# A change to a kernel

A Trainium2 kernel in raw Bass. Each change is traced through the code before it is run; then its result is given, and at the end why.

## The inputs

From the reference program:

~~~python
D_MODEL = 1024
BATCH = 1
SEQ = 128
DEPTH = 1
DEC_BATCH = 1
DEC_SEQ = 512
PAST_LEN = 128
GRID_W = 64
M_HEADS = 8
M_DK = 64
M_DV = 128
M_WIDTH = M_HEADS * M_DV
CHUNK = 64
A_HEADS = 16
KV_HEADS = 4
GROUP = A_HEADS // KV_HEADS
HEAD_DIM = 64
A_WIDTH = A_HEADS * HEAD_DIM
ROPE_THETA = 10000.0
Q_BLOCK = 128
D_FF = 2816
N_MOD = 9
EPS = 1e-6
MIX_SIZES = (M_HEADS * M_DK, M_HEADS * M_DK, M_WIDTH, M_WIDTH, 4 * M_HEADS,
             A_WIDTH, KV_HEADS * HEAD_DIM, KV_HEADS * HEAD_DIM, 2 * D_MODEL)
D_PROJ = sum(MIX_SIZES)
kernel_name = "hybrid_mlstm_gqa_flow_step"
_drawn_inputs = setup_inputs
def setup_inputs(seed: int = 0) -> dict:
    key = jax.random.key(seed)
    ks = jax.random.split(key, 24)
    nrm = jax.random.normal
    f_bias_base = jnp.stack([jnp.zeros((M_HEADS,)), jnp.linspace(3.0, 6.0, M_HEADS)])
    return {
        "x_prompt": nrm(ks[0], (BATCH, SEQ, D_MODEL), jnp.float32),
        "x_sample": nrm(ks[1], (DEC_BATCH, DEC_SEQ, D_MODEL), jnp.float32),
        "c": nrm(ks[2], (DEC_BATCH, D_MODEL), jnp.float32),
        "cache_k": nrm(ks[3], (DEC_BATCH, DEPTH, PAST_LEN, KV_HEADS, HEAD_DIM), jnp.float32),
        "cache_v": nrm(ks[4], (DEC_BATCH, DEPTH, PAST_LEN, KV_HEADS, HEAD_DIM), jnp.float32),
        "state_C": 0.5 * nrm(ks[5], (DEC_BATCH, DEPTH, 2, M_HEADS, M_DK, M_DV), jnp.float32),
        "state_n": 0.5 * nrm(ks[6], (DEC_BATCH, DEPTH, 2, M_HEADS, M_DK), jnp.float32),
        "state_m": 0.5 * nrm(ks[7], (DEC_BATCH, DEPTH, 2, M_HEADS), jnp.float32),
        "c_ctx": nrm(ks[8], (D_MODEL,), jnp.float32),
        "w_mod": 0.5 * D_MODEL ** -0.5 * nrm(ks[9], (DEPTH, D_MODEL, N_MOD * D_MODEL), jnp.float32),
        "b_mod": 0.02 * nrm(ks[10], (DEPTH, N_MOD * D_MODEL), jnp.float32),
        "norm_pre": 1.0 + 0.05 * nrm(ks[11], (DEPTH, 3, D_MODEL), jnp.float32),
        "norm_post": 1.0 + 0.05 * nrm(ks[12], (DEPTH, 3, D_MODEL), jnp.float32),
        "ffn_w_in": D_MODEL ** -0.5 * nrm(ks[13], (DEPTH, 2, D_MODEL, 2 * D_FF), jnp.float32),
        "ffn_w_out": D_FF ** -0.5 * nrm(ks[14], (DEPTH, 2, D_FF, D_MODEL), jnp.float32),
        "w_in_mix": D_MODEL ** -0.5 * nrm(ks[15], (DEPTH, D_MODEL, D_PROJ), jnp.float32),
        "mlstm_gate_bias": f_bias_base + 0.1 * nrm(ks[16], (DEPTH, 2, 2, M_HEADS), jnp.float32),
        "mlstm_norm": 1.0 + 0.05 * nrm(ks[17], (DEPTH, M_WIDTH), jnp.float32),
        "qk_norm": 1.0 + 0.05 * nrm(ks[18], (DEPTH, 2, HEAD_DIM), jnp.float32),
        "w_branch_m": M_WIDTH ** -0.5 * nrm(ks[19], (DEPTH, M_WIDTH, D_MODEL), jnp.float32),
        "w_branch_a": A_WIDTH ** -0.5 * nrm(ks[20], (DEPTH, A_WIDTH, D_MODEL), jnp.float32),
        "w_out": D_MODEL ** -0.5 * nrm(ks[21], (DEPTH, D_MODEL, D_MODEL), jnp.float32),
    }
def setup_inputs(seed=0):
    import zlib
    import numpy as np
    out = dict(_drawn_inputs(seed))
    spreads = {}
    factors = {'cache_k': 4.358,
     'cache_v': 3.71,
     'state_C': 4.986,
     'state_n': 8.0,
     'state_m': 8.0,
     'norm_post': 2.973,
     'mlstm_norm': 4.148}
    for name, (base, spread) in spreads.items():
        noise = np.random.default_rng([zlib.crc32(name.encode()), seed]).standard_normal(out[name].shape)
        drawn = base * np.exp(spread * noise) if base else spread * noise
        out[name] = __import__('jax').numpy.asarray(drawn.astype(out[name].dtype))
    for name, factor in factors.items():
        out[name] = (out[name] * factor).astype(out[name].dtype)
    return out
~~~

## The kernel

This version passes the check below. Parts that the changes do not touch are left out, as marked.

~~~python
from contextlib import ExitStack
import numpy as np
import concourse.bass as bass
from concourse import mybir
F32 = mybir.dt.float32
F32R = mybir.dt.float32r
ALU = mybir.AluOpType
ACT = mybir.ActivationFunctionType
AX = mybir.AxisListType
P = 128
D = 1024
KC = D // P
TP, TS = 128, 512
N = TP + TS
LAG = 3
BANK_A = 2
LN_EXP = "natural_log_exp_and_others"
NT = N // P
HALF = N // 2
DFF = 2816
NJ = DFF // P
PHASES = (8, 8, 6)
PAST = 128
H, DK, DV = 8, 64, 128
AH, KVH, HD = 16, 4, 64
GRID_W = 64
EPS = 1e-6
NMOD = 9
MOD_T = 4
MOD_W = MOD_T * P
MOD_FIRST = 2 * KC // MOD_T
MOD_LATER = NMOD * KC // MOD_T - MOD_FIRST
MOD_DVE = 2
MOD_K = ((0, 3), (3, 6), (6, 8))
RAWS = 4
GROUPS = ((0, slice(0, TP)), (1, slice(TP, N)))
L_GATE, L_MQ, L_MK, L_MV, L_AV, L_AK, L_AQ, L_MO, L_BM, L_BA, L_OUT, L_END = np.cumsum(
    [0, 1, 4, 4, 8, 2, 2, 8, 8, 16, 16, 8]).tolist()
FFN_TILES = 2 * NJ + KC * len(PHASES)
T_MIX = FFN_TILES
T_FFN1 = T_MIX + L_END
T_END = T_FFN1 + FFN_TILES
ROW_M, ROW_END = 2 + 2 * NT + 4 + 7, 2 + 2 * NT + 4 + 7 + 4 + 3
QK = L_MO - L_AK
NKC = L_AQ - L_AK
UNITS = NT * 4
HEADS = NT * AH
STATES = ((0, 0), (1, 0), (0, 1), (1, 4), (0, 2), (1, 3), (0, 3), (1, 2))
C_N = 6 * P + 2 * TS
R_N = H * P + 4 * P + P
V_PRE, V_POST, V_MN, V_CC, V_QG, V_KG, V_N = 72, 96, 120, 128, 144, 145, 146
class Tile:
    def __init__(self, c, i=0):
        self.c, self.i = c, i
        self.raw, self.slot = c % RAWS, c % 2
        self.n = 4 * i + c
        self.quad = i + c // 4
        self.pair = 2 * i + c // 2
    def plus(self, k):
        return Tile(self.c + k, self.i)
def build(nc, a):
    ctx = ExitStack()
    with ctx:
        def sem(name):
            return ctx.enter_context(nc.semaphore(name))
        def at(name, shape, dt, offset):
            return nc.alloc_sbuf_tensor_at(name, shape, dt, offset=offset)
        row = N * 4
        cur = [-(-nc.sbuf_base // 64) * 64]
        def place(name, shape, dt=F32):
            t = at(name, shape, dt, cur[0])
            cur[0] += -(-int(np.prod(shape[1:])) * 4 // 32) * 32
            return t
# ... lines 74 to 85 left out
        h_at = cur[0]
        h_hi = place("h_hi", [P, KC, N], F32R)
        h_lo = place("h_lo", [P, KC, N], F32R)
        raw = [place(f"raw{s}", [P, KC, P]) for s in range(RAWS)]
# ... lines 90 to 92 left out
        sb_at = cur[0]
        sb = [place(f"sb{s}", [P, N]) for s in range(2)]
        sq_at = cur[0]
        sq = [place(f"sq{s}", [P, N]) for s in range(2)]
# ... lines 97 to 157 left out
        psum = ctx.enter_context(nc.psum_tensor("psum", [P, 8, 512], F32))
        def half_out(slot, h):
            return psum[:, 2 * slot + h, 0:HALF]
        def qk(n):
            return ak[:, n, :] if n < NKC else aq[:, n - NKC, :]
        def both(slot):
            return psum[:, 2 * slot:2 * slot + 2, 0:HALF]
        def flat(slot):
            return psum[:, 2 * slot:2 * slot + 2, :].rearrange("p b n -> p (b n)")
        def halves(t):
            return t.rearrange("p (h n) -> p h n", h=2)
        def mod_out(n, bank=7):
            return psum[:, bank, n:n + P]
        ld_small, ld_row, ld_x = sem("ld_small"), sem("ld_row"), [sem(f"ld_x{c}") for c in range(NT)]
        raw_in = [sem(f"raw_in{s}") for s in range(RAWS)]
        raw_free = sem("raw_free")
        w_hi = sem("w_hi")
        tile_done = sem("tile_done")
        ev = [sem("ev0"), sem("ev1")]
        mod0_in = [sem(f"mod0_in{s}") for s in range(MOD_FIRST)]
        mod_in = [sem(f"mod_in{s}") for s in range(3)]
        mod0_mul, mod0_ev = sem("mod0_mul"), sem("mod0_ev")
        mod_mul, mod_done, mod_ev = sem("mod_mul"), sem("mod_done"), sem("mod_ev")
        mod_ready = sem("mod_ready")
        vec_t, v_ready, silc_ready = sem("vec_t"), sem("v_ready"), sem("silc_ready")
        post_ready, y_in = sem("post_ready"), sem("y_in")
        ysq_in, sq_sum, ystat_mm = sem("ysq_in"), sem("sq_sum"), sem("ystat_mm")
        x_t, x_ev = sem("x_t"), [sem("x_ev0"), sem("x_ev1")]
        sq_in, stat_mm = sem("sq_in"), sem("stat_mm")
        rb_ln, rb_ready = sem("rb_ln"), sem("rb_ready")
        pre_t, pre_h, pre_hi, h_rdy = sem("pre_t"), sem("pre_h"), sem("pre_hi"), sem("h_rdy")
        post_t, x_upd = sem("post_t"), sem("x_upd")
        g_hi_s, g_lo_s = sem("g_hi_s"), sem("g_lo_s")
        x_spill, x_back = sem("x_spill"), sem("x_back")
        tr_done, tr_ev = sem("tr_done"), sem("tr_ev")
        row_d, row_a, tok_t, tok_ev = sem("row_d"), sem("row_a"), sem("tok_t"), sem("tok_ev")
        st_in, kw_in, kv_done, st_upd = sem("st_in"), sem("kw_in"), sem("kv_done"), sem("st_upd")
        m_spread = sem("m_spread")
        front, e_min, e_exp, qw_in, s_in = (sem(n) for n in ("front", "e_min", "e_exp", "qw_in", "s_in"))
        nums, den_s, hm_in, ss_in, hm_sc, hm_t, hm_ev = (
            sem(n) for n in ("nums", "den_s", "hm_in", "ss_in", "hm_sc", "hm_t", "hm_ev"))
        ones_v, eps_in, dv = sem("ones_v"), sem("eps_in"), sem("dv")
        qk_st, qk_rb, qk_rs = sem("qk_st"), sem("qk_rb"), sem("qk_rs")
        rope, rope_out, rope_c, y_sum = sem("rope"), sem("rope_out"), sem("rope_c"), sem("y_sum")
        ak_sw = sem("ak_sw")
        ck_in, ck_t, ck_ev = sem("ck_in"), sem("ck_t"), sem("ck_ev")
        sc, nmx, aexp, rcp, p_nrm, atr, pta, ptb, pv, ha_ev = (sem(n) for n in (
            "sc", "nmx", "aexp", "rcp", "p_nrm", "atr", "pta", "ptb", "pv", "ha_ev"))
        mg, mg_hi, mg_lo = sem("mg"), sem("mg_hi"), sem("mg_lo")
        hah, hal, yh, yl = sem("hah"), sem("hal"), sem("yh"), sem("yl")
        ot, oe, out_st, misc_st = sem("ot"), [sem("oe0"), sem("oe1")], sem("out_st"), sem("misc_st")
        block = ctx.enter_context(nc.Block())
        @block.sync
        def _(sp):
            def load(t, src, nk=KC):
                sp.wait_ge(raw_free, t.n + 1)
                sp.dma_start(raw[t.raw][:, 0:nk, :].rearrange("p k c -> p (k c)"), src).then_inc(raw_in[t.raw], 16)
            def load_mod(n, part):
                lo, hi = MOD_K[part]
                if not (isinstance(n, int) and n == 0):
                    sp.wait_ge(mod_mul, 2 * (KC * (n - 1) + hi))
                src = pick(a["w_mod"][:, :, lo * MOD_W:hi * MOD_W], MOD_FIRST + n)
                sp.dma_start(mw[:, lo:hi, :].rearrange("p k c -> p (k c)"), src).then_inc(mod_in[part], 16)
            def pick(tiles, n):
                if isinstance(n, int):
                    return tiles[n]
                return tiles[bass.ds(n, 1)].rearrange("o p c -> p (o c)")
# ... lines 225 to 241 left out
                    def ahead(n, u):
                        if u == 0 and not (isinstance(n, int) and n in (0, MOD_LATER - 2)):
                            load_mod(n - 1, 2)
                        elif u >= 2:
                            load_mod(n, u - 2)
                    def load_in(i):
                        for u in range(4):
                            if not (isinstance(i, int) and f == 0 and p == 0 and i == 0):
                                load(Tile(base + u, i), pick(a["w_ffn_in"], f * 2 * NJ + 2 * j0 + 4 * i + u))
                            if f == 0 and p < 2:
                                ahead(it + i, u)
                    def load_out(i):
                        for u in range(4):
                            src = a["w_ffn_out"][:, :, j0 * P:(j0 + nj) * P]
                            load(Tile(base + u, i), pick(src, f * KC + 4 * i + u), nj)
                            if f == 0:
                                ahead(it + i, u)
# ... lines 259 to 280 left out
            def mix(lo, hi):
                for l in range(lo, hi):
                    load(Tile(T_MIX + l), a["w_mix"][l])
# ... lines 284 to 310 left out
            for hh in range(2):
                sp.dma_start(ak[hh * HD:(hh + 1) * HD, NKC:2 * NKC, :], ak[(1 - hh) * HD:(2 - hh) * HD, 0:NKC, :]).then_inc(ak_sw, 16)
            mix(L_AQ + 6, L_MO + 2)
            sp.wait_ge(ck_ev, 2)
            sp.dma_start(a["o_k"], ko[:, :]).then_inc(misc_st, 16)
# ... lines 316 to 319 left out
            sp.dma_start(x[:, :, :].rearrange("p k n -> p (k n)"), a["x_keep"]).then_inc(x_back, 16)
            mix(L_MO + 2, L_END)
            ffn(1, T_FFN1)
            for c in range(NT):
# ... lines 324 to 328 left out
        def _(pe):
# ... lines 330 to 343 left out
            def project_two(t0, t1, ready, first):
# ... lines 345 to 347 left out
                for step in range(KC + LAG):
                    if step < KC:
                        pe.wait_ge(ready, first + step + 1)
                    for t, k in ((t0, step), (t1, step - LAG)):
                        if not 0 <= k < KC:
                            continue
                        for h in range(2):
                            cols = slice(h * HALF, (h + 1) * HALF)
                            out = half_out(t.slot, h)
                            mm(out, whi[t.slot][:, k, :], h_hi[:, k, cols], start=(k == 0), stop=False)
                            mm(out, whi[t.slot][:, k, :], h_lo[:, k, cols], start=False, stop=False)
                            last = mm(out, wlo[t.slot][:, k, :], h_hi[:, k, cols], start=False, stop=(k == KC - 1))
                        if k == KC - 1:
                            last.then_inc(tile_done, 1)
            def modulate(s):
                pe.wait_ge(mod0_in[s], 16)
                for t in range(MOD_T):
                    out = mod_out(2 * (MOD_T * s + t)).rearrange("p (o g) -> p o g", g=2)
                    for k in range(KC):
                        both_c = silc[:, :, k].rearrange("p (o g) -> p o g", o=1).broadcast_to([P, P // 2, 2])
                        last = mm(out, mw0[s][:, k, t * P:(t + 1) * P], both_c, start=(k == 0), stop=(k == KC - 1))
                return last
            def sum_mod(n):
                pe.wait_ge(mod_mul, 2 * KC * (n + 1))
                pe.wait_ge(mod_ev, n + 1)
                sum_products(7).then_inc(mod_done, 1)
            def sum_products(bank):
                for t in range(MOD_T):
                    for g in range(2):
                        last = mm(mod_out(2 * t + g, bank), macc[:, g, t * P:(t + 1) * P], ones_d, start=True, stop=True)
                return last
            def stats_y(n):
                for part, src in enumerate((rb, sq[(KC - 1) % 2])):
                    if part == 0:
                        pe.wait_ge(sq_sum, (KC - 2) * (n + 1))
                    else:
                        pe.wait_ge(ysq_in, KC * (n + 1))
                    for h in range(2):
                        last = mm(half_out(2, h), ones_d, src[:, h * HALF:(h + 1) * HALF],
                                  start=(part == 0), stop=(part == 1))
                last.then_inc(ystat_mm, 1)
            def stats(n):
                for k in range(KC):
                    pe.wait_ge(sq_in, 8 * n + k + 1)
                    for h in range(2):
                        last = mm(half_out(2, h), ones_d, sq[k % 2][:, h * HALF:(h + 1) * HALF],
                                  start=(k == 0), stop=(k == KC - 1))
                    last.then_inc(stat_mm, 1)
# ... lines 396 to 407 left out
            def ffn(f, base):
                it, j0 = 0, 0
                for p, nj in enumerate(PHASES):
                    def tiles_in(i, lo=0):
                        for u in range(lo, 4):
                            project(Tile(base + u, i), KC, h_hi, h_lo)
                        if f == 0 and p < 2:
                            sum_mod(it + i)
                    if p == 0:
                        project_two(Tile(base), Tile(base + 1), h_rdy, 16 * f)
                        tiles_in(0, 2)
                        with pe.Fori(0, nj // 2 - 1) as i:
# ... lines 420 to 443 left out
            stats(1)
            def gemm(l, hi=h_hi, lo=h_lo, ready=None, first=0):
                project(Tile(T_MIX + l), KC, hi, lo, ready, first)
            def turn(jb):
                l = L_MK + jb if jb < 12 else L_AV + jb - 12
                t = Tile(T_MIX + l)
                pe.wait_ge(ev[t.slot], t.pair + 1)
                if jb >= 2:
                    pe.wait_ge(tr_ev, jb - 1)
                else:
                    pe.wait_ge(tok_ev, 2)
                src = mk[:, jb, :] if jb < 4 else sa[jb % 2][:, :]
                for c in range(NT):
                    last = tp(flat(2 + jb % 2)[:, c * P:(c + 1) * P], src[:, c * P:(c + 1) * P], ident)
                last.then_inc(tr_done, 1)
            def turn_gates():
# ... lines 460 to 470 left out
                last.then_inc(tok_t, 1)
            project_two(Tile(T_MIX), Tile(T_MIX + 1), h_rdy, KC)
            for l in range(2, L_AV):
                gemm(l)
                if l == L_MK:
                    turn_gates()
# ... lines 477 to 491 left out
            def spread_m(n):
                c, j = n // 4, n % 4
                tok = slice(c * P, (c + 1) * P)
                if n == 0:
                    pe.wait_ge(tok_ev, 2)
                else:
                    pe.wait_ge(e_min, n)
                bc = psum[:, 4, :].rearrange("p (d g t) -> p d g t", d=2, g=2)
                for hh in range(2):
                    last = mm(bc[:, :, hh, :], sel1[:, 2 * j + hh, :], nm[:, :, tok], start=True, stop=True)
                last.then_inc(m_spread, 1)
            def front_of(n):
                c, j = n // 4, n % 4
                tok = slice(c * P, (c + 1) * P)
                if n >= 1:
                    pe.wait_ge(s_in, n)
                if c > 0:
                    mm(psum[:, 5, P:3 * P].rearrange("p (d t) -> p d t", d=2), sel2[:, j, :], t1[:, :, tok],
                       start=True, stop=True)
                for hh in range(2):
                    half = slice(hh * DK, (hh + 1) * DK)
                    last = mm(psum[:, 5 + hh, 0:P], mk[half, j, tok], mq[half, j, tok], start=True, stop=True)
                last.then_inc(front, 1)
# ... lines 515 to 530 left out
            def turn_hm(n):
                pe.wait_ge(hm_sc, n + 1)
                if n >= 1:
                    pe.wait_ge(hm_ev, n)
                for hh in range(2):
                    last = tp(psum[:, 7, hh * P:(hh + 1) * P], hmt[:, n % 2, hh, :], ident)
                last.then_inc(hm_t, 1)
# ... lines 538 to 546 left out
            pe.wait_ge(hm_in, UNITS)
            gemm(L_AV)
            turn_hm(UNITS - 2)
            turn_hm(UNITS - 1)
            def qk_stats(n):
                t = Tile(T_MIX + L_AK + n)
                pe.wait_ge(ev[t.slot], t.pair + 1)
                if n >= 1:
                    pe.wait_ge(qk_rb, n)
                    pe.wait_ge(rope, n)
                for h in range(2):
                    mm(half_out(2, h), ones_h, sq[n % 2][:, h * HALF:(h + 1) * HALF], start=True, stop=True)
                mm(psum[:, 6, :], swap, qk(n)[:, TP:N], start=True, stop=True).then_inc(qk_st, 1)
            for l in range(L_AV, L_MO):
                if l > L_AV:
                    gemm(l)
                if l in (L_AV + 1, L_AV + 2):
                    turn(12 + l - 1 - L_AV)
# ... lines 565 to 597 left out
            def turn_p(k):
                c, s = k // AH, k % 2
                pe.wait_ge(p_nrm, k + 1)
                if k >= 2:
                    pe.wait_ge(ha_ev, k - 1)
                for b in range(1 if c == 0 else NT):
                    bank, o = (4 * s + 2, b) if b < BANK_A else (4 * s + 3, b - BANK_A)
                    last = tp(psum[:, bank, o * P:(o + 1) * P], sa[s][:, b * P:(b + 1) * P], ident)
                last.then_inc(atr, 1)
            def values(k):
                c, m, s = k // AH, k % AH // 2, k % 2
                pe.wait_ge(pta, k + 1)
                if c > 0:
                    pe.wait_ge(ptb, k + 1 - AH)
                tiles = [0] if c == 0 else list(range(1, NT + 1))
                for b, v in enumerate(tiles):
                    last = mm(psum[s * HD:(s + 1) * HD, 4 * s + 3, 3 * P:4 * P],
                              av[:, v, (m // 2) * HD:(m // 2 + 1) * HD], sb[s][:, b * P:(b + 1) * P],
                              start=(b == 0), stop=(b == len(tiles) - 1))
                last.then_inc(pv, 1)
            scores(0)
            for k in range(HEADS):
                if k + 1 < HEADS:
                    scores(k + 1)
                if k >= 1:
                    values(k - 1)
                turn_p(k)
            values(HEADS - 1)
            for l in range(L_MO, L_BM):
                if l == L_MO:
                    pe.wait_ge(ha_ev, HEADS)
                gemm(l)
            for m in range(KC):
                gemm(L_BM + 2 * m)
                gemm(L_BM + 2 * m + 1, m_hi, m_lo, mg_lo if m == 0 else None)
            for m in range(KC):
                gemm(L_BA + 2 * m)
                gemm(L_BA + 2 * m + 1, m_hi, m_lo, hal if m == 0 else None)
            for m in range(KC):
                gemm(L_OUT + m, h_hi, h_lo, yl if m == 0 else None)
            stats_y(1)
            stats(2)
            ffn(1, T_FFN1)
            stats_y(2)
            for k in range(KC):
                pe.wait_ge(x_upd, 2 * KC + k + 1)
                for c in range(NT - 1):
                    last = tp(flat(c)[:, k * P:(k + 1) * P], x[:, k, c * P:(c + 1) * P], ident)
            last.then_inc(ot, 1)
            pe.wait_ge(oe[0], 1)
            for k in range(KC):
                last = tp(flat(0)[:, k * P:(k + 1) * P], x[:, k, (NT - 1) * P:N], ident)
            last.then_inc(ot, 1)
        @block.scalar
        def _(act):
            fn, copy = act.activation, act.copy
            def split(t):
                act.wait_ge(raw_in[t.raw], 16 * (t.quad + 1))
                act.wait_ge(tile_done, t.n + 1)
                copy(whi[t.slot][:, :, :], raw[t.raw][:, :, :]).then_inc(w_hi, 1)
            def done(t):
                act.wait_ge(tile_done, t.n + 3)
            def inv_root(n):
                fn(halves(rb[:, :]), both(2), ACT.Ln, bias=epsc[:, 0:1]).then_inc(rb_ln, 1)
                act.wait_ge(rb_ln, n + 1)
                fn(rb[:, :], rb[:, :], ACT.Exp, scale=-0.5).then_inc(rb_ready, 1)
            def stats(n, ready):
                for k in range(KC):
                    ready(k)
                    if k >= 2:
                        act.wait_ge(stat_mm, 8 * n + k - 1)
                    fn(sq[k % 2][:, :], x[:, k, :], ACT.Square).then_inc(sq_in, 1)
                act.wait_ge(stat_mm, 8 * n + KC)
                inv_root(2 * n)
            def square_y(l, m, t):
                act.wait_ge(ev[t.slot], t.pair + 1)
                if m >= 2:
                    act.wait_ge(sq_sum, (KC - 2) * l + max(m - 2, 1))
                else:
                    act.wait_ge(stat_mm, KC * (l + 1))
                fn(sq[m % 2][:, :], y[:, m, :], ACT.Square).then_inc(ysq_in, 1)
                act.wait_ge(ysq_in, KC * l + m + 1)
                for g, cols in GROUPS:
                    last = fn(y[:, m, cols], y[:, m, cols], ACT.Copy, scale=post_s[:, l, m, g:g + 1])
                last.then_inc(y_in, 1)
            def root_y(l):
                act.wait_ge(ystat_mm, l + 1)
                inv_root(2 * l + 1)
            def normed(l):
                for k in range(KC):
                    act.wait_ge(pre_t, 8 * l + k + 1)
                    if k >= 2:
                        act.wait_ge(h_rdy, 8 * l + k - 1)
                    for g, cols in GROUPS:
                        last = fn(sb[k % 2][:, cols], sa[k % 2][:, cols], ACT.Identity,
                                  bias=mod[:, 3 * l * KC + k, g:g + 1], scale=pre_s[:, l, k, g:g + 1])
                    last.then_inc(pre_h, 1)
                    act.wait_ge(pre_h, 8 * l + k + 1)
                    copy(h_hi[:, k, :], sb[k % 2][:, :]).then_inc(pre_hi, 1)
            act.wait_ge(v_ready, 1)
            fn(silc[:, :, :], vT[:, V_CC:V_QG].rearrange("p (g k) -> p g k", g=2), ACT.Silu).then_inc(silc_ready, 1)
            for k in range(0, KC, 2):
                act.wait_ge(x_t, k + 1)
                copy(x[:, k, :], flat(0)[:, 0:N]).then_inc(x_ev[0], 1)
            act.wait_ge(eps_in, 2)
            act.preload_act_table_set(LN_EXP)
            stats(0, lambda k: act.wait_ge(x_ev[k % 2], k // 2 + 1))
            split(Tile(0))
            split(Tile(1))
            act.wait_ge(mod_ready, 1)
            normed(0)
            def ffn(f, base):
                j0 = 0
                for p, nj in enumerate(PHASES):
                    with act.Fori(0, nj // 2) as i:
                        for u in range(4):
                            t = Tile(base + u, i)
                            s = t.c // 2 % 2
                            if u % 2 == 0:
                                done(t)
                                fn(halves(sa[s][:, :]), both(t.slot), ACT.Silu).then_inc(ev[t.slot], 1)
                                split(t.plus(2))
                            else:
                                split(t.plus(2))
                                act.wait_ge(ev[t.slot], t.pair + 1)
                                out = g_hi[:, bass.ds(2 * i + u // 2, 1), :].rearrange("p o n -> p (o n)")
                                copy(out, sb[s][:, :]).then_inc(g_hi_s, 1)
                    base += 2 * nj
                    tail = f == 1 and p == len(PHASES) - 1
                    def outs(t, m):
                        done(t)
                        if p == 0:
                            dst = y[:, bass.ds(m, 1), :].rearrange("p o (h n) -> p (o h) n", h=2)
                            copy(dst, both(t.slot)).then_inc(ev[t.slot], 1)
# ... lines 732 to 784 left out
            def squares(n):
                act.wait_ge(hm_in, n + 1)
                for hh in range(2):
                    last = fn(sq[1][:, (2 * (n % 2) + hh) * P:(2 * (n % 2) + hh + 1) * P], hmt[:, n % 2, hh, :], ACT.Square, accum_out=ss[:, n % 2, hh:hh + 1])
                last.then_inc(ss_in, 1)
                act.wait_ge(ss_in, 3 * n + 1)
                fn(ss[:, n % 2, :], ss[:, n % 2, :], ACT.Ln, bias=epsc[:, 0:1], scale=1.0 / DV).then_inc(ss_in, 1)
                act.wait_ge(ss_in, 3 * n + 2)
                fn(ss[:, n % 2, :], ss[:, n % 2, :], ACT.Exp, scale=-0.5).then_inc(ss_in, 1)
            def store_hm(n):
                c, j = n // 4, n % 4
                act.wait_ge(hm_t, n + 1)
                for hh in range(2):
                    g = 2 * j + hh
                    last = fn(hm[:, g, c * P:(c + 1) * P], psum[:, 7, hh * P:(hh + 1) * P], ACT.Copy,
                              scale=vT[:, V_MN + g:V_MN + g + 1])
                last.then_inc(hm_ev, 1)
# ... lines 802 to 811 left out
            def inv_rms(e):
                act.wait_ge(qk_st, e + 1)
                if e >= 1:
                    act.wait_ge(rope_out, e)
                fn(halves(rb[:, :]), both(2), ACT.Ln, bias=epsc[:, 0:1]).then_inc(qk_rb, 1)
                act.wait_ge(qk_rb, e + 1)
                fn(rb[:, :], rb[:, :], ACT.Exp, scale=-0.5).then_inc(qk_rs, 1)
            for l in range(L_AV, L_MO):
                t = Tile(T_MIX + l)
                done(t)
# ... lines 822 to 835 left out
            def take_p(k):
                c, s = k // AH, k % 2
                act.wait_ge(atr, k + 1)
                if k >= 2:
                    act.wait_ge(pv, k - 1)
                w = P if c == 0 else BANK_A * P
                copy(sb[s][:, 0:w], psum[:, 4 * s + 2, 0:w]).then_inc(pta, 1)
            def store_ha(k):
                c, m, s = k // AH, k % AH // 2, k % 2
                half = slice(s * HD, (s + 1) * HD)
                act.wait_ge(pv, k + 1)
                copy(ha[half, m, c * P:(c + 1) * P], psum[half, 4 * s + 3, 3 * P:4 * P]).then_inc(ha_ev, 1)
            for k in range(HEADS):
                c, s = k // AH, k % 2
                act.wait_ge(nmx, 2 * k + 2)
# ... lines 851 to 857 left out
                if k >= 2:
                    store_ha(k - 2)
            take_p(HEADS - 1)
            store_ha(HEADS - 2)
            store_ha(HEADS - 1)
            def high(k, dst, src, ready, count, out):
                act.wait_ge(ready, count)
                copy(dst[:, k, :], src).then_inc(out, 1)
            for l in range(L_MO, L_END):
                t = Tile(T_MIX + l)
                done(t)
                if l < L_BM:
                    m = l - L_MO
                    if m >= 2:
                        act.wait_ge(mg, m - 1)
                    fn(halves(sa[m % 2][:, :]), both(t.slot), ACT.Sigmoid).then_inc(ev[t.slot], 1)
                elif l < L_OUT:
                    m, gate = (l - L_BM) % 16 // 2, (l - L_BM) % 2 == 0
                    if gate:
                        if m >= 2:
# ... lines 878 to 880 left out
                else:
                    m = l - L_OUT
                    act.wait_ge(yl, m + 1)
                    copy(halves(y[:, m, :]), both(t.slot)).then_inc(ev[t.slot], 1)
                if l == L_END - 1:
                    square_y(1, m, t)
                split(t.plus(2))
                if L_OUT <= l < L_END - 1:
                    act.wait_ge(post_ready, 2)
                    square_y(1, m, t)
                if L_MO < l <= L_BM:
                    m = l - 1 - L_MO
                    high(m, m_hi, sb[m % 2][:, :], mg, m + 1, mg_hi)
                if l == L_BA - 1:
                    for k in range(KC):
                        high(k, m_hi, ha[:, k, :], ha_ev, HEADS, hah)
                if l == L_OUT - 2:
                    act.preload_act_table_set(LN_EXP)
                    for k in range(KC - 1):
                        high(k, h_hi, y[:, k, :], y_sum, k + 1, yh)
                if l == L_OUT - 1:
                    high(KC - 1, h_hi, y[:, KC - 1, :], y_sum, KC, yh)
            root_y(1)
            stats(2, lambda k: act.wait_ge(x_upd, KC + k + 1))
            normed(2)
            ffn(1, T_FFN1)
            root_y(2)
            for c in range(0, NT, 2):
                act.wait_ge(ot, c // (NT - 1) + 1)
                copy(otok[c][:, :], flat(c % (NT - 1))).then_inc(oe[0], 1)
        @block.vector
        def _(dve):
            tt, ts, stt, copy = dve.tensor_tensor, dve.tensor_scalar, dve.scalar_tensor_tensor, dve.tensor_copy
            steps = [0]
            def step(ins):
                steps[0] += 1
                ins.then_inc(dv, 1)
                dve.wait_ge(dv, steps[0])
            def split(t):
                dve.wait_ge(w_hi, t.n + 1)
                tt(wlo[t.slot][:, :, :], raw[t.raw][:, :, :], whi[t.slot][:, :, :].bitcast(F32),
                   ALU.subtract).then_inc(raw_free, 1)
            def done(t):
                dve.wait_ge(tile_done, t.n + 3)
            def inverse(n):
                dve.wait_ge(rb_ready, n + 1)
            def normed(l):
                def low(k):
                    dve.wait_ge(pre_hi, 8 * l + k + 1)
                    tt(h_lo[:, k, :], sb[k % 2][:, :], h_hi[:, k, :].bitcast(F32), ALU.subtract).then_inc(h_rdy, 1)
                for k in range(KC):
                    if k >= 2:
                        dve.wait_ge(pre_h, 8 * l + k - 1)
                    tt(sa[k % 2][:, :], x[:, k, :], rb[:, :], ALU.mult).then_inc(pre_t, 1)
                    if k >= 1:
                        low(k - 1)
                low(KC - 1)
            def add_square(l, m):
                dve.wait_ge(ysq_in, KC * l + m + 1)
                if m == 1:
                    tt(rb[:, :], sq[0][:, :], sq[1][:, :], ALU.add).then_inc(sq_sum, 1)
                elif m >= 2:
                    dve.wait_ge(sq_sum, (KC - 2) * l + m - 1)
                    tt(rb[:, :], rb[:, :], sq[m % 2][:, :], ALU.add).then_inc(sq_sum, 1)
            def residual(l):
                def add(k):
                    dve.wait_ge(post_t, 8 * l + k + 1)
                    tt(x[:, k, :], x[:, k, :], sa[k % 2][:, :], ALU.add).then_inc(x_upd, 1)
                for k in range(KC):
                    if k >= 2:
                        dve.wait_ge(x_upd, 8 * l + k - 1)
                    dve.wait_ge(y_in, KC * l + k + 1)
                    tt(sa[k % 2][:, :], y[:, k, :], rb[:, :], ALU.mult).then_inc(post_t, 1)
                    if k >= 1:
                        add(k - 1)
                add(KC - 1)
            def per_group(col):
                return vT[:, col:col + KC].rearrange("p (k o) -> p k o", o=1).broadcast_to([P, KC, 2])
            def scales(l, which):
                if which == "pre":
                    step(stt(pre_s[:, l, :, :], mod[:, (3 * l + 1) * KC:(3 * l + 2) * KC, :], 1.0,
                             per_group(V_PRE + l * KC), ALU.add, ALU.mult))
                else:
                    stt(post_s[:, l, :, :], mod[:, (3 * l + 2) * KC:(3 * l + 3) * KC, :], 0.5 if l != 1 else 1.0,
                        per_group(V_POST + l * KC), ALU.mult, ALU.mult).then_inc(post_ready, 1)
            def over_k(w, ks, done_mul, before):
                for k in ks:
                    for g in range(2):
                        acc, by = macc[:, g, :], silc[:, g, k:k + 1]
                        if k == 0:
                            last = ts(acc, w[:, k, :], by, None, ALU.mult)
                        else:
                            dve.wait_ge(done_mul, before + 2 * k + g - 1)
                            last = stt(acc, w[:, k, :], by, acc, ALU.mult, ALU.add)
                        last.then_inc(done_mul, 1)
            def multiply(n, part):
                dve.wait_ge(mod_in[part], 16 * (n + 1))
                over_k(mw, range(*MOD_K[part]), mod_mul, 2 * KC * n)
            def take_mod(n):
                dve.wait_ge(mod_done, n + 2)
                take_sums(MOD_T * (MOD_FIRST + n), 7)
            def take_sums(lo, bank):
                bias = vT[:, bass.ds(lo, MOD_T)].rearrange("p (t o) -> p t o", o=1).broadcast_to([P, MOD_T, 2])
                stt(mod[:, bass.ds(lo, MOD_T), :], mod_out(0, bank)[:, 0:2 * MOD_T].rearrange("p (t g) -> p t g", g=2),
                    float(D), bias, ALU.mult, ALU.add).then_inc(mod_ev, 1)
# ... lines 986 to 1011 left out
            def ffn(f, base):
                it = j0 = 0
                for p, nj in enumerate(PHASES):
                    with dve.Fori(0, nj // 2) as i:
                        for u in range(4):
# ... lines 1017 to 1019 left out
                            if u % 2:
                                g = t.plus(-1)
                                done(t)
                                dve.wait_ge(ev[g.slot], g.pair + 1)
                                tt(halves(sb[s][:, :]), halves(sa[s][:, :]), both(t.slot), ALU.mult).then_inc(ev[t.slot], 1)
                            if f == 0 and p < 2 and u < 3:
                                multiply(it + i, u)
                            if u % 2:
                                dve.wait_ge(g_hi_s, NJ * f + j0 + 2 * i + u // 2 + 1)
                                jj = bass.ds(2 * i + u // 2, 1)
                                tt(g_lo[:, jj, :].rearrange("p o n -> p (o n)"), sb[s][:, :],
                                   g_hi[:, jj, :].rearrange("p o n -> p (o n)").bitcast(F32),
                                   ALU.subtract).then_inc(g_lo_s, 1)
# ... lines 1033 to 1040 left out
                    def outs(t, m):
                        if p > 0:
                            done(t)
                            yv = y[:, bass.ds(m, 1), :].rearrange("p o (h n) -> p (o h) n", h=2)
                            tt(yv, yv, both(t.slot), ALU.add).then_inc(ev[t.slot], 1)
                    if p == len(PHASES) - 1:
# ... lines 1047 to 1049 left out
                        for u in range(KC):
                            if (f == 0 or u < KC - 2) and u < KC - 1:
                                split(Tile(base + u + 2))
                            if u == KC - 1:
                                add_square(2 * f, u - 1)
                            outs(Tile(base + u), u)
                            if 1 <= u < KC - 1:
                                add_square(2 * f, u - 1)
                            if f == 0 and u == KC - 1:
                                split(Tile(base + u + 2))
# ... lines 1060 to 1089 left out
            def take_turned(jb):
                dve.wait_ge(tr_done, jb + 1)
                if jb < 4:
                    dst = mkt[:, :, jb * P:(jb + 1) * P]
                elif jb < 12:
                    dst = vt[:, :, jb - 4, 0:DV]
                else:
                    dst = av[:, 0:NT, (jb - 12) * P:(jb - 11) * P]
                copy(dst, flat(2 + jb % 2)[:, 0:N].rearrange("p (c t) -> p c t", c=NT)).then_inc(tr_ev, 1)
            rows = [0]
            def row_step(ins, wait=True):
                rows[0] += 1
                ins.then_inc(row_d, 1)
                if wait:
                    dve.wait_ge(row_d, rows[0])
            def forget():
                t = Tile(T_MIX)
                dve.wait_ge(ev[t.slot], t.pair + 1)
                row_step(stt(t1[:, :, :], gf[:, :, :], -1.0, gf[:, :, :], ALU.mult, ALU.max))
# ... lines 1109 to 1134 left out
                def tiles(v):
                    return v[:, :, :].rearrange("h d (c t) -> h (d c) t", t=P)
                def spread(v):
                    return v[:, :, :].rearrange("h d (c o) -> h (d c) o", o=1).broadcast_to([H, 2 * NT, P])
# ... lines 1139 to 1142 left out
            def take_gates():
                dve.wait_ge(tok_t, 2)
                copy(tk[:, :, :, :, :].rearrange("p q c d h -> p (q c d h)"), psum[:, 4, 0:3 * NT * 2 * H]).then_inc(tok_ev, 1)
                copy(ab[:, :, :].rearrange("p j c -> p (j c)"), psum[:, 5, 0:8 * NT]).then_inc(tok_ev, 1)
                dve.wait_ge(tok_ev, 2)
# ... lines 1148 to 1210 left out
            def outputs(n):
# ... lines 1212 to 1221 left out
                dve.wait_ge(den_s, 4 * n + 3)
                tmp = sb[0][:, 0:4 * P].rearrange("p (g d v) -> p g d v", g=2, d=2)
                for hh in range(2):
                    r = den[:, hh, :].rearrange("p (d o) -> p d o", o=1).broadcast_to([P, 2, DV])
# ... lines 1226 to 1231 left out
            def scale_hm(n):
                dve.wait_ge(ss_in, 3 * n + 3)
                r = ss[:, n % 2, :].rearrange("p (g o) -> p g o", o=1).broadcast_to([P, 2, DV])
                tt(hmt[:, n % 2, :, :], hmt[:, n % 2, :, :], r, ALU.mult).then_inc(hm_sc, 1)
# ... lines 1236 to 1244 left out
            def turn_halves(e):
                dst = qk(e)
                lat = dst[:, TP:N]
                dve.wait_ge(qk_st, e + 1)
                tt(sb[0][:, 0:TS], psum[:, 6, :], sin, ALU.mult).then_inc(rope, 1)
                tt(lat, lat, cos, ALU.mult).then_inc(rope_c, 1)
                dve.wait_ge(rope_c, 2 * e + 1)
                tt(lat, lat, sb[0][:, 0:TS], ALU.add).then_inc(rope_c, 1)
                dve.wait_ge(rope_c, 2 * e + 2)
                dve.wait_ge(qk_rs, e + 1)
                tt(dst, dst, rb[:, :], ALU.mult).then_inc(rope_out, 1)
            for l in range(L_AV, L_MO):
                split(Tile(T_MIX + l + 2))
                if l in (L_AV + 1, L_AV + 2):
# ... lines 1259 to 1268 left out
            def top(k):
                c, s = k // AH, k % 2
                w = P if c == 0 else N
                dve.wait_ge(sc, k + 1)
                dve.reduce_max(amax[:, s:s + 1], flat(2 * s)[:, 0:w], AX.X).then_inc(nmx, 1)
                dve.wait_ge(nmx, 2 * k + 1)
                ts(amax[:, s:s + 1], amax[:, s:s + 1], -HD ** -0.5, None, ALU.mult).then_inc(nmx, 1)
            def divide(k):
                c, s = k // AH, k % 2
                w = P if c == 0 else N
                dve.wait_ge(aexp, k + 1)
                dve.reciprocal(arec[:, s:s + 1], asum[:, s:s + 1]).then_inc(rcp, 1)
                dve.wait_ge(rcp, k + 1)
                ts(sa[s][:, 0:w], sa[s][:, 0:w], arec[:, s:s + 1], None, ALU.mult).then_inc(p_nrm, 1)
            def take_last(k):
                s = k % 2
                dve.wait_ge(atr, k + 1)
                dve.wait_ge(pv, k - 1)
                copy(sb[s][:, BANK_A * P:N], psum[:, 4 * s + 3, 0:N - BANK_A * P]).then_inc(ptb, 1)
            for k in range(HEADS):
                top(k)
                if k - 1 >= AH:
                    take_last(k - 1)
                divide(k)
            take_last(HEADS - 1)
            def low_m(m):
                dve.wait_ge(mg_hi, m + 1)
                tt(m_lo[:, m, :], sb[m % 2][:, :], m_hi[:, m, :].bitcast(F32), ALU.subtract).then_inc(mg_lo, 1)
            for l in range(L_MO, L_END):
                t = Tile(T_MIX + l)
                split(t.plus(2))
                if l < L_BM:
                    m = l - L_MO
                    dve.wait_ge(ev[t.slot], t.pair + 1)
                    if m >= 2:
                        dve.wait_ge(mg_lo, m - 1)
                    tt(sb[m % 2][:, :], hm[:, m, :], sa[m % 2][:, :], ALU.mult).then_inc(mg, 1)
                    if m >= 1:
                        low_m(m - 1)
                elif l < L_OUT:
                    m, gate = (l - L_BM) % 16 // 2, (l - L_BM) % 2 == 0
                    if l == L_BM:
                        low_m(KC - 1)
                    if gate:
                        dve.wait_ge(ev[t.slot], t.pair + 1)
                    elif l < L_BA:
                        done(t)
                        tt(halves(y[:, m, :]), halves(sa[m % 2][:, :]), both(t.slot), ALU.mult).then_inc(ev[t.slot], 1)
                    else:
                        done(t)
                        if m >= 2:
                            dve.wait_ge(y_sum, m - 1)
                        else:
                            dve.wait_ge(mg_lo, KC)
                        tt(halves(sb[m % 2][:, :]), halves(sa[m % 2][:, :]), both(t.slot), ALU.mult).then_inc(ev[t.slot], 1)
                        dve.wait_ge(ev[t.slot], t.pair + 1)
                        tt(y[:, m, :], y[:, m, :], sb[m % 2][:, :], ALU.add).then_inc(y_sum, 1)
                if l == L_BA - 1:
                    for k in range(KC):
                        dve.wait_ge(hah, k + 1)
                        tt(m_lo[:, k, :], ha[:, k, :], m_hi[:, k, :].bitcast(F32), ALU.subtract).then_inc(hal, 1)
                if l in (L_OUT - 2, L_OUT - 1):
                    for k in range(KC - 1) if l == L_OUT - 2 else (KC - 1,):
                        dve.wait_ge(yh, k + 1)
                        tt(h_lo[:, k, :], y[:, k, :], h_hi[:, k, :].bitcast(F32), ALU.subtract).then_inc(yl, 1)
                if l > L_OUT:
                    add_square(1, l - 1 - L_OUT)
            inverse(3)
            dve.wait_ge(x_back, 16)
            residual(1)
            inverse(4)
            dve.wait_ge(x_upd, 2 * KC)
            normed(2)
            ffn(1, T_FFN1)
            inverse(5)
            residual(2)
            for c in range(1, NT, 2):
                dve.wait_ge(ot, 1)
                copy(otok[c][:, :], flat(c)).then_inc(oe[1], 1)
def constants():
    c = np.zeros((P, C_N), np.float32)
    r = np.arange(P)
    c[:, 0:P] = np.eye(P)
    c[:, P:2 * P] = 1.0 / D
    c[:, 2 * P:3 * P] = (r[:, None] // HD == r[None, :] // HD) / HD
    for p in range(P):
        if p % 32 < 16:
            c[p + 16, 3 * P + p] = -1.0
        else:
            c[p - 16, 3 * P + p] = 1.0
    c[:, 4 * P:5 * P] = np.where(r[:, None] <= r[None, :], 0.0, -1e4)
    c[:, 5 * P:6 * P] = np.where(r[:, None] >= r[None, :], 0.0, -1e4)
# ... lines 1361 to 1373 left out
def lay_out(i):
    f = lambda n: np.asarray(i[n])
    def tiles(w, order=None):
        k, n = w.shape
        w = w.reshape(k // P, P, n // P, P).transpose(2, 1, 0, 3)
        return w.reshape(n // P, P, k)
# ... lines 1380 to 1383 left out
    gates = np.tile(mg.reshape(D, 4, 1, H), (1, 1, 4, 1)).reshape(D, P)
    def paired(g, w):
        return np.stack([tiles(g), tiles(w)], 1).reshape(2 * KC, P, D)
# ... lines 1387 to 1405 left out
OUTS = (("o_yp", (1, TP, D)), ("o_ys", (1, TS, D)), ("o_k", (PAST, KVH * HD)), ("o_v", (PAST, KVH * HD)),
        ("o_C", (1, 1, 2, H, DK, DV)), ("o_n", (1, 1, 2, H, DK)), ("o_m", (1, 1, 2, H)))
def kernel(**inputs):
# ... lines 1409 to 1412 left out
    for name, v in lay_out(inputs).items():
        v = np.ascontiguousarray(v)
        arrays[f"in_{name}"] = v
        a[name] = nc.dram_tensor(f"in_{name}", v.shape, mybir.dt.from_np(v.dtype), kind="ExternalInput").ap()
    for name, shape in OUTS:
        a[name] = nc.dram_tensor(name, shape, F32, kind="ExternalOutput").ap()
    a["x_keep"] = nc.dram_tensor("x_keep", (P, KC * N), F32, kind="Internal").ap()
# ... lines 1420 to 1426 left out
~~~

## The check

Each version is built for the chip and then run in the instruction-level simulator with its race detector on. The run must end, and the outputs must be finite and agree with the reference within bounds. A version can fail by a data race, a semaphore race, a deadlock, NaN or inf, wrong values, a read of memory that it has not written, or a refusal by the build. The simulator fills memory that was never written with NaN and refuses most reads of bytes that still belong to an earlier tile.

## Change 1, to the kernel above

~~~diff
--- before.py
+++ after.py
@@ -185,7 +185,7 @@
         x_t, x_ev = sem("x_t"), [sem("x_ev0"), sem("x_ev1")]
         sq_in, stat_mm = sem("sq_in"), sem("stat_mm")
         rb_ln, rb_ready = sem("rb_ln"), sem("rb_ready")
-        pre_t, pre_h, pre_hi, h_rdy = sem("pre_t"), sem("pre_h"), sem("pre_hi"), sem("h_rdy")
+        pre_t, pre_h, pre_hi, h_rdy = sem("pre_t"), sem("pre_h"), [sem("pre_hi0"), sem("pre_hi1")], sem("h_rdy")
         post_t, x_upd = sem("post_t"), sem("x_upd")
         g_hi_s, g_lo_s = sem("g_hi_s"), sem("g_lo_s")
         x_spill, x_back = sem("x_spill"), sem("x_back")
@@ -622,10 +622,10 @@
                 if k >= 1:
                     values(k - 1)
                 turn_p(k)
+            pe.wait_ge(ha_ev, HEADS - 1)
+            gemm(L_MO)
             values(HEADS - 1)
-            for l in range(L_MO, L_BM):
-                if l == L_MO:
-                    pe.wait_ge(ha_ev, HEADS)
+            for l in range(L_MO + 1, L_BM):
                 gemm(l)
             for m in range(KC):
                 gemm(L_BM + 2 * m)
@@ -692,8 +692,9 @@
                         last = fn(sb[k % 2][:, cols], sa[k % 2][:, cols], ACT.Identity,
                                   bias=mod[:, 3 * l * KC + k, g:g + 1], scale=pre_s[:, l, k, g:g + 1])
                     last.then_inc(pre_h, 1)
-                    act.wait_ge(pre_h, 8 * l + k + 1)
-                    copy(h_hi[:, k, :], sb[k % 2][:, :]).then_inc(pre_hi, 1)
+                    if k % 2 == 0:
+                        act.wait_ge(pre_h, 8 * l + k + 1)
+                        copy(h_hi[:, k, :], sb[k % 2][:, :]).then_inc(pre_hi[0], 1)
             act.wait_ge(v_ready, 1)
             fn(silc[:, :, :], vT[:, V_CC:V_QG].rearrange("p (g k) -> p g k", g=2), ACT.Silu).then_inc(silc_ready, 1)
             for k in range(0, KC, 2):
@@ -926,7 +927,10 @@
                 dve.wait_ge(rb_ready, n + 1)
             def normed(l):
                 def low(k):
-                    dve.wait_ge(pre_hi, 8 * l + k + 1)
+                    if k % 2:
+                        dve.wait_ge(pre_h, 8 * l + k + 1)
+                        copy(h_hi[:, k, :], sb[k % 2][:, :]).then_inc(pre_hi[1], 1)
+                    dve.wait_ge(pre_hi[k % 2], 4 * l + k // 2 + 1)
                     tt(h_lo[:, k, :], sb[k % 2][:, :], h_hi[:, k, :].bitcast(F32), ALU.subtract).then_inc(h_rdy, 1)
                 for k in range(KC):
                     if k >= 2:
@@ -1296,6 +1300,8 @@
                 tt(m_lo[:, m, :], sb[m % 2][:, :], m_hi[:, m, :].bitcast(F32), ALU.subtract).then_inc(mg_lo, 1)
             for l in range(L_MO, L_END):
                 t = Tile(T_MIX + l)
+                if l == L_END - 1:
+                    add_square(1, KC - 2)
                 split(t.plus(2))
                 if l < L_BM:
                     m = l - L_MO
@@ -1331,7 +1337,7 @@
                     for k in range(KC - 1) if l == L_OUT - 2 else (KC - 1,):
                         dve.wait_ge(yh, k + 1)
                         tt(h_lo[:, k, :], y[:, k, :], h_hi[:, k, :].bitcast(F32), ALU.subtract).then_inc(yl, 1)
-                if l > L_OUT:
+                if L_OUT < l < L_END - 1:
                     add_square(1, l - 1 - L_OUT)
             inverse(3)
             dve.wait_ge(x_back, 16)
~~~

### Trace

**1. The diff, hunk by hunk.**
- Semaphores: `pre_hi` becomes a list of two.
- PE: the wait on `ha_ev` drops from `HEADS` (80) to 79. `gemm(L_MO)` moves ahead of `values(79)`, and the other gemms start at `L_MO + 1`. PSUM banks 2, 3 and 7 are touched.
- ACT `normed`: only even k copies `sb` into `h_hi`, counted by `pre_hi[0]`. The self-wait on `pre_h` goes for odd k.
- DVE `normed.low`: odd k waits `pre_h`, copies into `h_hi`, counts `pre_hi[1]`. All k wait `pre_hi[k % 2] >= 4l + k//2 + 1`.
- DVE tail loop: `add_square(1, 6)` moves from the end of l = L_END-1 to before its `split`. The later guard becomes `L_OUT < l < L_END - 1`.

**2. Names and counts of pre_hi.**
The printed uses are the ACT increment, the DVE increment and the DVE wait, and all are indexed. Roughly 114 semaphores result, under the 256 on the core, of which some are reserved. For l=0, even k = 0,2,4,6 wait 1,2,3,4 on `pre_hi[0]`, and odd k = 1,3,5,7 wait 1,2,3,4 on `pre_hi[1]`. For l=2, k=7 waits 8+3+1 = 12, which is three layers of four. Each semaphore has one incrementing engine, so no wait can be met by a different increment.

**3. Is the DVE copy legal, and does it round?**
`copy` in the vector block is `dve.tensor_copy`. `h_hi` is F32R in SBUF, and the vector engine already writes the F32R `h_lo`. The write converts to the same output dtype as the scalar copy did. The subtraction then uses the stored `h_hi`, so the high and low parts still sum to `sb`.

**4. DVE read after its own write.**
The Trainium skill (VectorE page) warns that the DRAIN does not make a same-engine read-after-write safe. Here the copy increments `pre_hi[1]` and `dve.wait_ge(pre_hi[k % 2], ...)` stands before the `tt` that reads `h_hi`. That wait is the closing line.

**5. Can the odd copy read sb too early, or can ACT overwrite it?**
For l=0, k=1, `low(1)` waits `pre_h >= 2`; the second group's activation carries that increment, and ScalarE is FIFO. ACT next writes `sb[1]` at k=3, after `h_rdy >= 2`, which is the end of `low(1)`'s `tt`. The copy ended before that `tt` began. At k=7 the buffer next changes in work that follows the projections, and `project_two` waits all eight `h_rdy`.

**6. ACT without its odd self-wait.**
After activation k=1, ACT goes to k=2, which reads `sa[0]` and writes `sb[0]`; neither is touched by k=1. The write of `sb[0]` waits `h_rdy >= 1`, and `low(0)` had waited for the ACT copy through `pre_hi[0]`. After k=7 in layers 0 and 2, `Silu` writes `sa` only after `done(t)`, whose tile needed `h_rdy` 8, hence `pre_h` 8. For layer 1 the following ACT lines are left out, but the projection there also begins with `project_two(..., h_rdy, KC)`.

**7. Older users of the h_hi bytes.**
DVE now writes odd columns of `h_hi`, where ACT did. Does it inherit ACT's ordering against old PE readers and anything placed at `h_at`? Its wait on `pre_h >= 8l + k + 1` comes after every wait ACT had passed, `mod_ready` in layer 0 included. PE reads `h_hi[:, k]` after `h_rdy`, which DVE raises after the copy.

**8. Can normed lock up?**
DVE at k=2 issues `pre_t` 3 and enters `low(1)`, which needs `pre_h` 2. ACT's activation 1 needs only `pre_t` 2. At k=4, `low(3)` needs activation 3, which needs `h_rdy` 2 from the finished `low(1)`. The last, `low(7)`, needs activation 7, which needs `h_rdy` 6 from `low(5)`. There is no cycle.

**9. Banks of the early gemm.**
T_MIX = 44 + 24 = 68 and L_MO = 29, so the tile is 97, slot 1, banks 2 and 3. Head 79 has s=1: scores in banks 4 and 5, transposes in 6 and 7, values in bank 7. Head 78 has s=0: transposes in 2 and 3, values in bank 3 columns 384:512. So the conflict is with head 78 alone.

`ha_ev >= 79` means `store_ha(78)` has read bank 3. That needed `pv` 79 from `values(78)`, which itself waited `pta` 79 and `ptb` 63. The `take_last` calls cover heads 16 to 79, so 63 is exactly head 78. All ACT and DVE reads of banks 2 and 3 are over. The new `start` clears only banks 2 and 3, while the accumulation of head 79 is in bank 7.

**10. Does the early gemm deadlock?**
`ha_ev` 79 requires ACT to pass `take_p(79)` (`atr` 80, `pv` 78) and then `store_ha(78)` (`pv` 79). `values(78)` and `turn_p(79)` are both issued in the k=79 trip, before the wait. The body of `project` is left out. DVE `split` of tile 97 is printed at l=27 before attention. ACT's split precedes its `done(97)`; its exact line is in the left-out part. `values(79)` then needs `pta` 80 and `ptb` 64, from `take_p(79)` and the trailing `take_last(79)`. Neither waits on the gemm's consumers.

**11. Who relied on the gemm coming after ha_ev 80?**
- m=0: ACT writes `sa[0]` after `store_ha(79)`, and `turn_p(78)` is long past. DVE writes `sb[0]` after tile 97's `ev`; `values(78)`, its last reader, precedes that gemm.
- m=1: DVE writes `sb[1]` after tile 98's `ev`, and PE issues gemm 98 after `values(79)`. Matmuls complete in program order (the Trainium skill, TensorE page), so the read of `sb[1]` is finished.
- Tile 98 writes banks 0 and 1, whose last score readers, for head 78, finished before `p_nrm` 79, which `turn_p(78)` waited for.
- `ha` is read by ACT with `high(..., ha_ev, HEADS, hah)` and by DVE after `hah`.
- The waits before the `x_back` reload (lines 316 to 319) are left out; nothing can be concluded from them.

**12. The moved add_square.**
At l=76 DVE now waits `ysq_in >= 15`, from ACT's `square_y(1, 6)` at l=75. That square needs `sq_sum >= 10`, from `add_square(1, 4)` at DVE l=74. ACT's own `split(77)` precedes that square and is matched by DVE's l=75 split. At l=76 ACT's `square_y(1, 7)` needs `sq_sum >= 11`, from `add_square(1, 5)` at DVE l=75. ACT then splits tile 146, and DVE's `split` follows. The moved add itself waits `sq_sum >= 11` and leaves 12, the value `stats_y(1)` asks for. Trips l=70..75 cover m=0..5, so m=6 runs exactly once.

**13. Weighing.**
No fault was found in printed lines. The riskiest new access is `gemm(L_MO)` over banks 2 and 3, closed by `pe.wait_ge(ha_ev, HEADS - 1)`. The remaining doubt is the left-out wait before the `x` reload. The forecast is that the version passes.

Verdict before the run: it passes the check (chance of passing: 88 in 100).

### Result

The version passed the check.

## Why change 1 passed

A near version failed with a semaphore race:

~~~text
SemaphoreRace: Activation (I-10381) increments semaphore 146:pre_hi from 2 to 3 and is not ordered after DVE (I-12846)'s wait for it >= 2, which can be met by DVE (I-12844) (incremented it to 2) and also by this update: on hardware the wait may pass after either.
~~~

From that version to this one:

~~~diff
--- before.py
+++ after.py
@@ -186,5 +186,5 @@
         sq_in, stat_mm = sem("sq_in"), sem("stat_mm")
         rb_ln, rb_ready = sem("rb_ln"), sem("rb_ready")
-        pre_t, pre_h, pre_hi, h_rdy = sem("pre_t"), sem("pre_h"), sem("pre_hi"), sem("h_rdy")
+        pre_t, pre_h, pre_hi, h_rdy = sem("pre_t"), sem("pre_h"), [sem("pre_hi0"), sem("pre_hi1")], sem("h_rdy")
         post_t, x_upd = sem("post_t"), sem("x_upd")
         g_hi_s, g_lo_s = sem("g_hi_s"), sem("g_lo_s")
@@ -695,5 +695,5 @@
                     if k % 2 == 0:
                         act.wait_ge(pre_h, 8 * l + k + 1)
-                        copy(h_hi[:, k, :], sb[k % 2][:, :]).then_inc(pre_hi, 1)
+                        copy(h_hi[:, k, :], sb[k % 2][:, :]).then_inc(pre_hi[0], 1)
             act.wait_ge(v_ready, 1)
             fn(silc[:, :, :], vT[:, V_CC:V_QG].rearrange("p (g k) -> p g k", g=2), ACT.Silu).then_inc(silc_ready, 1)
@@ -930,6 +930,6 @@
                     if k % 2:
                         dve.wait_ge(pre_h, 8 * l + k + 1)
-                        copy(h_hi[:, k, :], sb[k % 2][:, :]).then_inc(pre_hi, 1)
-                    dve.wait_ge(pre_hi, 8 * l + k + 1)
+                        copy(h_hi[:, k, :], sb[k % 2][:, :]).then_inc(pre_hi[1], 1)
+                    dve.wait_ge(pre_hi[k % 2], 4 * l + k // 2 + 1)
                     tt(h_lo[:, k, :], sb[k % 2][:, :], h_hi[:, k, :].bitcast(F32), ALU.subtract).then_inc(h_rdy, 1)
                 for k in range(KC):
~~~

The easiest place to break was the hand-over of `h_hi` now that two engines write it: ACT copies even k, DVE copies odd k. In the near version both copies incremented the one `pre_hi`, and DVE waited `pre_hi >= 8 * l + k + 1`. The message names that: DVE's wait for 2, in `low(1)`, could be met by DVE's own copy or by ACT's later increment from 2 to 3, the copy for k=2. ACT's k=2 work waits `pre_t >= 3`, which DVE raises before it enters `low(1)`, then `h_rdy >= 8 * l + k - 1` = 1, which `low(0)` raises, and ACT's own `pre_h >= 3`, so nothing holds ACT's k=2 copy behind DVE's wait in `low(1)` or behind DVE's own copy there, which that wait counts.

Here each semaphore has one incrementing engine: `.then_inc(pre_hi[0], 1)` on ACT and `.then_inc(pre_hi[1], 1)` on DVE, with `dve.wait_ge(pre_hi[k % 2], 4 * l + k // 2 + 1)`. For k=1 only DVE's first odd copy can meet the wait. The increment for k=2 reaches only `pre_hi[0]`; the next one after k=0's that could meet the k=0 wait comes after `h_rdy >= 1`, which `low(0)` raises past that wait. The rule, that a wait must not be satisfiable by one increment and also, in its place, by another unordered one, comes from the message.

On a chip. No chip run of this version is shown, and a pass in the simulator leaves that open.

The trace in hindsight. The forecast was right. Steps 2, 4 and 6 decided it: one incrementer per semaphore, DVE's wait between its copy and the subtraction, and `h_rdy >= 1` before ACT's k=2 write. Step 2's words "no wait can be met by a different increment" hold: with a single incrementer whose increments are all on its copies, as here, a later increment is ordered after those that the wait counted; for even k the `h_rdy` waits of step 6 also order it after the wait. Step 5 recounts: k=3 waits `h_rdy >= 2`. Step 9 recounts: tile 97, slot 1, banks 2 and 3. Step 12 recounts: 15, 10, 11 and 12. Steps 6, 10 and 11 touched left-out lines (ACT after layer 1's `normed`, `project`, the waits before the `x_back` load); the pass settles those doubts for the checker.

To carry over. When copies that fed one counting semaphore are divided between two engines, check for each wait whether the other engine's next increment could meet it unordered; a semaphore per engine, with recounted thresholds, removes that.
